# A change to a kernel

A Trainium2 kernel in raw Bass. Each change is traced through the code before it is run; then its result is given, and at the end why.

## The inputs

From the reference program:

~~~python
D_MODEL = 1024
BATCH = 1
SEQ = 2048
DEPTH = 2
N_A_LAYERS = DEPTH // 2
N_B_LAYERS = DEPTH - N_A_LAYERS
ALPHA = (2.0 * DEPTH) ** 0.25
BETA = (8.0 * DEPTH) ** -0.25
LN_EPS = 1e-5
A_HEADS = 4
A_DQK = D_MODEL // 8
A_DV = D_MODEL // 4
A_CHUNK = 64
A_PROJ = 2 * A_HEADS * A_DQK + 2 * A_HEADS * A_DV + 2 * A_HEADS
A_NORM_EPS = 1e-6
B_WINDOWS = (128, 512, 2048)
B_DILATIONS = (1, 4, 16)
B_GROUPS = 3
B_HEADS = 8
B_HEAD_DIM = 64
B_WIDTH = B_HEADS * B_HEAD_DIM
ROPE_THETA = 10000.0
MOE_GROUPS = 4
MOE_EXPERTS_PER_GROUP = 8
MOE_EXPERTS = MOE_GROUPS * MOE_EXPERTS_PER_GROUP
MOE_TOPK = 2
MOE_HIDDEN = D_MODEL // 4
MOE_BLOCK = 128
kernel_name = "yoco_mlstm_dilated_hmoe_deepnorm_adaln"
_drawn_inputs = setup_inputs
def setup_inputs(seed: int = 0) -> dict:
    key = jax.random.key(seed)
    ks = jax.random.split(key, 24)
    f32 = jnp.float32
    d = D_MODEL
    nrm = lambda k, shp: jax.random.normal(k, shp, f32)
    x = nrm(ks[0], (BATCH, SEQ, d))
    c = nrm(ks[1], (BATCH, d))
    offs = jax.random.randint(ks[2], (BATCH, 1), 0, 1024, dtype=jnp.int32)
    positions = (offs + jnp.arange(SEQ, dtype=jnp.int32)[None, :]).astype(jnp.int32)
    ada_w = nrm(ks[3], (DEPTH, d, 6 * d)) * (0.1 * d ** -0.5)
    ada_b = nrm(ks[4], (DEPTH, 6 * d)) * 0.01
    ln_g = 1.0 + 0.02 * nrm(ks[5], (DEPTH, 2, d))
    ln_b = 0.02 * nrm(ks[6], (DEPTH, 2, d))
    a_w_in = nrm(ks[7], (N_A_LAYERS, d, A_PROJ)) * d ** -0.5
    i_bias = 0.1 * nrm(ks[8], (N_A_LAYERS, A_HEADS))
    f_bias = jnp.linspace(3.0, 6.0, A_HEADS, dtype=f32)[None, :] + 0.1 * nrm(ks[9], (N_A_LAYERS, A_HEADS))
    a_b_gate = jnp.concatenate([i_bias, f_bias], axis=-1)
    a_norm_g = 1.0 + 0.02 * nrm(ks[10], (N_A_LAYERS, A_HEADS * A_DV))
    a_w_out = nrm(ks[11], (N_A_LAYERS, A_HEADS * A_DV, d)) * ((A_HEADS * A_DV) ** -0.5 * BETA)
    b_w_kv = nrm(ks[12], (d, 2 * B_GROUPS * B_WIDTH)) * d ** -0.5
    b_w_q = nrm(ks[13], (N_B_LAYERS, d, B_GROUPS * B_WIDTH)) * d ** -0.5
    b_w_o = nrm(ks[14], (N_B_LAYERS, B_WIDTH, d)) * (B_WIDTH ** -0.5 * BETA)
    moe_w_r1 = nrm(ks[15], (DEPTH, d, MOE_GROUPS)) * d ** -0.5
    moe_b_r1 = 0.01 * nrm(ks[16], (DEPTH, MOE_GROUPS))
    moe_w_r2 = nrm(ks[17], (DEPTH, d, MOE_EXPERTS)) * d ** -0.5
    moe_b_r2 = 0.01 * nrm(ks[18], (DEPTH, MOE_EXPERTS))
    moe_w_gate = nrm(ks[19], (DEPTH, MOE_EXPERTS, d, MOE_HIDDEN)) * d ** -0.5
    moe_w_up = nrm(ks[20], (DEPTH, MOE_EXPERTS, d, MOE_HIDDEN)) * d ** -0.5
    moe_w_down = nrm(ks[21], (DEPTH, MOE_EXPERTS, MOE_HIDDEN, d)) * (MOE_HIDDEN ** -0.5 * BETA)
    return {"x": x, "c": c, "positions": positions, "ada_w": ada_w, "ada_b": ada_b,
            "ln_g": ln_g, "ln_b": ln_b, "a_w_in": a_w_in, "a_b_gate": a_b_gate, "a_norm_g": a_norm_g,
            "a_w_out": a_w_out, "b_w_kv": b_w_kv, "b_w_q": b_w_q, "b_w_o": b_w_o,
            "moe_w_r1": moe_w_r1, "moe_b_r1": moe_b_r1, "moe_w_r2": moe_w_r2, "moe_b_r2": moe_b_r2,
            "moe_w_gate": moe_w_gate, "moe_w_up": moe_w_up, "moe_w_down": moe_w_down}
def setup_inputs(seed=0):
    import zlib
    import numpy as np
    out = dict(_drawn_inputs(seed))
    spreads = {}
    factors = {'ada_b': 3.64, 'a_norm_g': 18.5, 'moe_b_r1': 8.0, 'moe_b_r2': 6.613}
    for name, (base, spread) in spreads.items():
        noise = np.random.default_rng([zlib.crc32(name.encode()), seed]).standard_normal(out[name].shape)
        drawn = base * np.exp(spread * noise) if base else spread * noise
        out[name] = __import__('jax').numpy.asarray(drawn.astype(out[name].dtype))
    for name, factor in factors.items():
        out[name] = (out[name] * factor).astype(out[name].dtype)
    return out
~~~

## The kernel

This version passes the check below. Parts that the changes do not touch are left out, as marked.

~~~python
from contextlib import ExitStack
import numpy as np
import concourse.bass as bass
from concourse import mybir
F32 = mybir.dt.float32
F32R = mybir.dt.float32r
I32 = mybir.dt.int32
U32 = mybir.dt.uint32
ALU = mybir.AluOpType
ACT = mybir.ActivationFunctionType
AX_X = mybir.AxisListType.X
ds = bass.ds
P = 128
D = 1024
S = 2048
DEPTH = 2
NT = S // P
KD = D // P
ALPHA = (2.0 * DEPTH) ** 0.25
LN_EPS = 1e-5
AH, DQK, DV = 4, D // 8, D // 4
# ... lines 22 to 26 left out
G, BH, DH = 3, 8, 64
BW = BH * DH
# ... lines 29 to 39 left out
CH = 512
# ... lines 41 to 64 left out
def wait_from(eng, sem, count):
    if not (isinstance(count, int) and count <= 0):
        eng.wait_ge(sem, count)
def skewed(eng, stages):
    most, least = max(lead for _, lead in stages), min(lead for _, lead in stages)
    first = 2 - least + (least % 2)
    last = NT - most - (NT - most - first) % 2
    def step(i, parity, whole):
        for stage, lead in stages:
            if whole or 0 <= i + lead < NT:
                stage(i + lead, (parity + lead) % 2)
    for i in range(-most, first):
        step(i, i % 2, False)
    with eng.Fori(0, (last - first) // 2) as n:
        for j in range(2):
            step(n * 2 + first + j, j, True)
    for i in range(last, NT - least):
        step(i, i % 2, False)
class Phase:
    def __init__(self, nc, name):
        self.nc, self.name, self.stack, self.sems = nc, name, ExitStack(), []
    def sb(self, name, shape, dtype=F32):
        return self.stack.enter_context(self.nc.sbuf_tensor(f"{self.name}_{name}", shape, dtype))
    def ps(self, name, shape, dtype=F32):
        return self.stack.enter_context(self.nc.psum_tensor(f"{self.name}_{name}", shape, dtype))
    def sem(self, name):
        s = self.stack.enter_context(self.nc.semaphore(f"{self.name}_{name}"))
        self.sems.append(s.num)
        return s
# ... lines 94 to 150 left out
def modulation(nc, d):
    NCH = 6 * D // CH
    WB, KP = 4, KD // 2
    with Phase(nc, "mod") as ph:
# ... lines 155 to 162 left out
        c_in, cond_ready, part_ready = ph.sem("c_in"), ph.sem("cond_ready"), ph.sem("part_ready")
        w_in = [ph.sem(f"w_in{j}") for j in range(WB)]
        acc_ready, row_ready = ph.sem("acc_ready"), ph.sem("row_ready")
        stored, waited = [ph.sem(f"stored{j}") for j in range(2)], ph.sem("waited")
# ... lines 167 to 172 left out
        with nc.Block() as block:
            @block.sync
            def _(sp):
                sp.dma_start(c_sb[:, :], d["c"].rearrange("b (p k) -> (b p) k", k=KD)).then_inc(c_in, 16)
                tables.load(sp)
                sp.sem_inc(row_ready, WB)
                def step(n, j):
                    sp.wait_ge(row_ready, n + 1)
                    sp.dma_start(w[:, j, :, :], w_dram[:, :, ds(n * CH, CH)]).then_inc(w_in[j], 16)
                    sp.dma_start(b[:, j, :], d["ada_b"][0:1, ds(n * CH, CH)]).then_inc(w_in[j], 16)
                chunks(sp, step)
                tables.finish(sp)
            @block.scalar
            def _(act):
                act.wait_ge(c_in, 16)
                nc.scalar.activation(cond[:, :], c_sb[:, :], ACT.Silu).then_inc(cond_ready, 1)
                tables.sines(act)
                def step(n, j):
                    act.wait_ge(row_ready, n + (WB + 1))
                    settle(act, waited)
                    act.dma_start(d["mod"][0:1, ds(n * CH, CH)], row[:, j % 2, :]).then_inc(stored[j % 2], 16)
                chunks(act, step)
                for j in range(2):
                    act.wait_ge(stored[j], 16 * NCH // 2 + 16)
            @block.tensor
            def _(pe):
                pe.wait_ge(cond_ready, 1)
                def step(n, j):
                    pe.wait_ge(w_in[j], (n - j) * (32 // WB) + 32)
                    pe.wait_ge(row_ready, n + (WB - 1))
                    out = acc[j % 2][0:1, :]
                    for k in range(KP):
                        nc.tensor.matmul(out, cond[:, k:k + 1], w[:, j, k, :], start=(k == 0), stop=False)
                    pe.wait_ge(part_ready, n + 2)
                    nc.tensor.matmul(out, ones[:, :], part[:, j % 2, :], start=False, stop=True).then_inc(acc_ready, 1)
                chunks(pe, step)
            @block.vector
            def _(dve):
                for j in range(2):
                    dve.sem_inc(stored[j], 16)
# ... lines 213 to 216 left out
                def step(n, j):
# ... lines 218 to 229 left out
                    dve.wait_ge(stored[j % 2], 8 * (n - j % 2) + 16)
# ... lines 231 to 235 left out
def project_qk(nc, d):
    NM = S // MACRO
    NGT = 2 * AH
    WC = 2 * QK + NGT
    RING = AH
    with Phase(nc, "pqk") as ph:
        wst = ph.sb("wst", [P, KD, WC])
        ws = ph.sb("ws", [P, 2, KD, WC], F32R)
# ... lines 244 to 250 left out
        whi_ready, wlo_ready, mm_ready, q_ev, k_ev, g_ev, g_done = (
            ph.sem(s) for s in ("whi_ready", "wlo_ready", "mm_ready", "q_ev", "k_ev", "g_ev", "g_done"))
        b_in, st_q, st_k, st_g, waited = (ph.sem(s) for s in ("b_in", "st_q", "st_k", "st_g", "waited"))
        WK = 2
# ... lines 255 to 264 left out
        with nc.Block() as block:
            @block.sync
            def _(sp):
# ... lines 268 to 273 left out
                def store(m, j):
                    tok = ds(m * MACRO, MACRO)
                    sp.wait_ge(q_ev, AH * m + AH)
                    settle(sp, waited)
                    sp.dma_start(d["qkT"][0:AH, :, tok].rearrange("h p t -> p h t"), out[:, 0:AH, :]).then_inc(st_q, 16)
                    sp.wait_ge(k_ev, AH * m + AH)
                    settle(sp, waited)
                    sp.dma_start(d["qkT"][AH:2 * AH, :, tok].rearrange("h p t -> p h t"), out[:, AH:2 * AH, :]).then_inc(st_k, 16)
                    sp.wait_ge(g_ev, m + 1)
                    settle(sp, waited)
# ... lines 284 to 288 left out
            def _(pe):
                def product(out_bank, cols, j, pieces=None):
                    for k in range(KD):
                        if pieces is not None and k % WK == 0:
                            pe.wait_ge(wlo_ready, pieces + k // WK + 1)
# ... lines 294 to 296 left out
                def step(m, j):
                    pe.wait_ge(hi_ready, m + 1)
                    pe.wait_ge(lo_ready, m + 1)
                    for h in range(2 * AH):
# ... lines 301 to 304 left out
                        product(mm[h % RING][:, :], slice(h * P, (h + 1) * P), j, h // AH * NP if isinstance(m, int) and m == 0 and h % AH == 0 else None).then_inc(mm_ready, 1)
                    wait_from(pe, g_ev, m)
                    product(gt[0:NGT, :], slice(2 * QK, WC), j).then_inc(g_done, 1)
                macros(pe, step)
            @block.scalar
            def _(act):
                def rows_hi(m, j):
                    act.wait_ge(h_in, 16 * m + 16)
                    wait_from(act, g_done, m - 1)
                    nc.scalar.activation(hT[:, j, 0, :, :], full[:, :, :], ACT.Copy).then_inc(hi_ready, 1)
# ... lines 315 to 317 left out
                for g in range(NP):
                    act.wait_ge(wq_in[g], 16)
                    rows = slice(g * WK, (g + 1) * WK)
                    nc.scalar.activation(ws[:, 0, rows, 0:QK], wst[:, rows, 0:QK], ACT.Copy).then_inc(whi_ready, 1)
                rows_hi(0, 0)
                for g in range(NP):
                    act.wait_ge(wk_in[g], 32)
                    rows = slice(g * WK, (g + 1) * WK)
                    nc.scalar.activation(ws[:, 0, rows, QK:WC], wst[:, rows, QK:WC], ACT.Copy).then_inc(whi_ready, 1)
                def step(m, j):
                    if not (isinstance(m, int) and m == NM - 1):
                        act.wait_ge(lo_ready, m + 1)
                        settle(act, waited)
                        load(m + 1)
                        rows_hi(m + 1, 1 - j)
                    for h in range(AH):
# ... lines 334 to 336 left out
                        nc.scalar.activation(out[:, h, :], mm[h][:, :], ACT.Copy).then_inc(q_ev, 1)
                macros(act, step)
            @block.vector
            def _(dve):
                def weights_lo(cut, before):
                    for g in range(NP):
                        dve.wait_ge(whi_ready, before + g + 1)
                        rows = slice(g * WK, (g + 1) * WK)
                        nc.vector.tensor_tensor(ws[:, 1, rows, cut], wst[:, rows, cut], ws[:, 0, rows, cut], ALU.subtract).then_inc(wlo_ready, 1)
                def rows_lo(m, j):
                    dve.wait_ge(hi_ready, m + 1)
                    nc.vector.tensor_tensor(hT[:, j, 1, :, :], full[:, :, :], hT[:, j, 0, :, :], ALU.subtract).then_inc(lo_ready, 1)
# ... lines 349 to 366 left out
def gate_rows(nc, d):
    with Phase(nc, "gr") as ph:
# ... lines 369 to 385 left out
        g_in, c_in, out_done = ph.sem("g_in"), ph.sem("c_in"), ph.sem("out_done")
# ... lines 387 to 390 left out
        with nc.Block() as block:
            @block.sync
            def _(sp):
                sp.dma_start(raw[:, :, :], d["gates"].rearrange("g h t -> h g t")).then_inc(g_in, 16)
                sp.dma_start(ident[:, :], d["consts"][:, C_ID:C_ID + P]).then_inc(c_in, 16)
                sp.dma_start(sel[:, :, :], d["consts"][0:AH, C_SEL:C_SEL + AH * P].rearrange("k (h p) -> k h p", h=AH)).then_inc(c_in, 16)
                sp.wait_ge(rows_ready, 1)
                sp.dma_start(d["rowbm"], rowbm[:, :]).then_inc(out_done, 16)
                sp.wait_ge(cols_done, 1)
                sp.dma_start(d["colq"], colq[:, :, :, :].rearrange("p c q h -> p (c q h)")).then_inc(out_done, 16)
                sp.dma_start(d["decay"], decay[:, :, :, :].rearrange("p a h c -> p (a h c)")).then_inc(out_done, 16)
                sp.wait_ge(out_done, 48)
            @block.scalar
            def _(act):
                act.wait_ge(g_in, 16)
                nc.scalar.activation(t0[:, :], raw[:, 1, :], ACT.Abs)
                act.drain()
                nc.scalar.activation(t0[:, :], t0[:, :], ACT.Exp, scale=-1.0)
                act.drain()
                nc.scalar.activation(t1[:, :], t0[:, :], ACT.Ln, bias=1.0).then_inc(act_done, 1)
                act.wait_ge(dve_done, 1)
                nc.scalar.activation(quant[0:AH, :], u[:, :], ACT.Copy)
                nc.scalar.activation(quant[32:32 + AH, :], m[:, :], ACT.Exp, scale=-1.0)
                act.wait_ge(dve_done, 2)
                nc.scalar.activation(quant[64:64 + AH, :], t1[:, :], ACT.Exp)
                nc.scalar.activation(small[:, 3, :], small[:, 1, :], ACT.Exp)
                act.drain().then_inc(rows_ready, 1)
            @block.vector
            def _(dve):
# ... lines 420 to 433 left out
                nc.vector.tensor_tensor(u[:, :], raw[:, 0, :], b[:, :], ALU.subtract)
                nc.vector.tensor_tensor(rowbm[:, :], b[:, :], m[:, :], ALU.subtract)
# ... lines 436 to 438 left out
                nc.vector.tensor_tensor(chunks(t0[:, :]), chunks(rowbm[:, :]), small[:, 0, :].rearrange("h (c o) -> h c o", o=1).to_broadcast([AH, NT, P]), ALU.add)
                nc.vector.tensor_tensor(chunks(t1[:, :]), chunks(u[:, :]), bm_last.to_broadcast([AH, NT, P]), ALU.add)
# ... lines 441 to 451 left out
            def _(pe):
                pe.wait_ge(c_in, 32)
                pe.wait_ge(rows_ready, 1)
                for c in range(NT):
                    if c >= 4:
                        pe.wait_ge(dve_done, 2 + c - 3)
                    nc.tensor.transpose(tp[c % 4][:, 0, :], quant[:, c * P:(c + 1) * P], ident[:, :]).then_inc(pe_done, 1)
                for h in range(AH):
                    nc.tensor.matmul(dc[:, 0, h, :], sel[:, h, :], small[:, 0, :], start=True, stop=True)
                    ins = nc.tensor.matmul(dc[:, 1, h, :], sel[:, h, :], small[:, 3, :], start=True, stop=True)
                ins.then_inc(pe_done, 1)
def mlstm(nc, d, mw):
    with Phase(nc, "ml") as ph:
# ... lines 465 to 467 left out
        og = ph.sb("og", [P, 2, D])
# ... lines 469 to 471 left out
        decay = ph.sb("decay", [P, 2, AH, NT])
        cq = ph.sb("cq", [P, 2, NQT, AH])
        dk = ph.sb("dk", [P, 2, 2, AH])
# ... lines 475 to 481 stand in the diff
        sc = ph.sb("sc", [P, 2, AH, P])
        qs = ph.sb("qs", [P, 2, AH, P])
# ... lines 484 to 488 left out
        ht = ph.sb("ht", [P, 2, AH, DV])
        stats = ph.sb("stats", [P, AH, 6])
        mv = ph.sb("mv", [P, 2, AH, 2])
        std = ph.sb("std", [P, 2, 3, AH])
# ... lines 493 to 495 left out
        c_in, k_ready = ph.sem("c_in"), ph.sem("k_ready")
        qk_in = [ph.sem(f"qk_in{j}") for j in range(2)]
        v_in = [ph.sem(f"v_in{j}") for j in range(2)]
        og_in = [ph.sem(f"og_in{j}") for j in range(2)]
# ... lines 500 to 506 stand in the diff
            def _(sp):
                def load_qk(c, j):
                    wait_from(sp, sc_ready, c - 1)
                    settle(sp, waited)
# ... lines 511 to 513 left out
                def load_v(c, j):
                    wait_from(sp, upd_ready, c - 1)
                    settle(sp, waited)
                    sp.dma_start(v[:, j, :, :].rearrange("p h e -> p (h e)"), d["vo"][ds(c * P, P), 0:D]).then_inc(v_in[j], 16)
                def load_og(c, j):
                    wait_from(sp, y_ready, c - 1)
                    settle(sp, waited)
                    sp.dma_start(og[:, j, :], d["vo"][ds(c * P, P), D:2 * D]).then_inc(og_in[j], 16)
                def store(c, j):
                    sp.wait_ge(y_ready, c + 1)
                    settle(sp, waited)
                    sp.dma_start(d["y"][ds(c * P, P), :], y[:, j, :]).then_inc(stored[j], 16)
                sp.dma_start(rowbm[:, :], d["rowbm"]).then_inc(c_in, 16)
                sp.dma_start(colq[:, :, :, :].rearrange("p c q h -> p (c q h)"), d["colq"]).then_inc(c_in, 16)
                sp.dma_start(decay[:, :, :, :].rearrange("p a h c -> p (a h c)"), d["decay"]).then_inc(c_in, 16)
# ... lines 529 to 535 stand in the diff
                skewed(sp, [(load_v, 2), (load_qk, 3), (load_og, 0), (load_later, 0), (store, -2)])
                for j in range(2):
# ... lines 538 to 544 stand in the diff
                    wait_from(pe, iw_ready, c)
                    wait_from(pe, kw_ready, c)
                    pe.wait_ge(qk_in[j], 16 * (c - j) + 32)
# ... lines 548 to 554 left out
                def numerators(c, j):
# ... lines 556 to 559 left out
                    wait_from(pe, ht_ready, c)
# ... lines 561 to 568 left out
                    for h in range(AH):
                        ins = nc.tensor.matmul(bU[h // 2][:, h % 2, :], kw[:, j, h, :], v[:, j, h, :], start=True, stop=True)
                    ins.then_inc(upd_ready, 1)
# ... lines 572 to 578 stand in the diff
                    wait_from(act, sc_ready, c)
                    for h in range(AH):
                        ins = nc.scalar.activation(iwb[:, h, :], bR[:, h, :], ACT.Exp, bias=dk[:, j, 0, h:h + 1])
                    ins.then_inc(iw_ready, 1)
                    wait_from(act, upd_ready, c - 1)
                    for h in range(AH):
                        ins = nc.scalar.activation(kw[:, j, h, :], bK[:, h, :], ACT.Copy, scale=cq[:, j, QWS, h:h + 1])
                    ins.then_inc(kw_ready, 1)
                def own_weights(c, j):
                    act.wait_ge(dwin_ready, c + 1)
                    nc.scalar.activation(dw[:, :, :], dw[:, :, :], ACT.Exp).then_inc(dw_ready, 1)
                def root(c, j):
                    act.wait_ge(v_ready, c + 1)
# ... lines 592 to 598 stand in the diff
                skewed(act, [(weights, 1), (own_weights, 1), (divide, 0), (root, -1)])
            @block.vector
            def _(dve):
                nc.vector.memset(C[:, :, :], 0.0)
# ... lines 603 to 609 stand in the diff
                        ins = nc.vector.scalar_tensor_tensor(C[:, h, :], C[:, h, :], dk[:, j, 1, h:h + 1], bU[h // 2][:, h % 2, :], ALU.mult, ALU.add)
                    ins.then_inc(state_ready, 1)
                def columns(c, j):
# ... lines 613 to 626 left out
                def denominators(c, j):
# ... lines 628 to 633 left out
                    nc.vector.reciprocal(rden[:, j, :], den[:, :]).then_inc(rden_ready, 1)
                    nc.vector.tensor_tensor(n[:, :], n[:, :], bD[:, AH:2 * AH], ALU.add)
                def statistics(c, j):
                    dve.wait_ge(ht_ready, c + 1)
                    for h in range(AH):
                        nc.vector.bn_stats(stats[:, h, :], ht[:, j, h, :])
                    dve.drain()
                    for h in range(AH):
                        nc.vector.bn_aggr(mv[:, j, h, :], stats[:, h, :])
                    dve.drain()
                    nc.vector.tensor_scalar(std[:, j, 0, :], mv[:, j, :, 1], A_NORM_EPS, None, ALU.add).then_inc(v_ready, 1)
                def normalise(c, j):
                    dve.wait_ge(std_ready, c + 1)
                    nc.vector.reciprocal(std[:, j, 2, :], std[:, j, 1, :])
                    dve.drain()
                    for h in range(AH):
                        ins = nc.vector.tensor_scalar(ht[:, j, h, :], ht[:, j, h, :], mv[:, j, h, 0:1], std[:, j, 2, h:h + 1], ALU.subtract, ALU.mult)
# ... lines 651 to 667 stand in the diff
        for stage, lead in stages:
            if 0 <= i + lead < NT:
                stage(i + lead, (i + lead) % 2)
class MixerWeights:
    def __init__(self, nc, stack, l):
        self.l, self.K = l, KD if l == 0 else BW // P
        self.w = stack.enter_context(nc.sbuf_tensor(f"mw{l}_w", [P, self.K, D], F32))
# ... lines 675 to 685 stand in the diff
        pool.wait_ge(self.gain_in, 16)
        nc.gpsimd.tensor_scalar(self.gain[:, :], self.gain[:, :], 1.0, None, ALU.add)
        pool.drain()
        for n, (rows, cut) in enumerate(self.pieces):
            pool.wait_ge(self.w_in[n], 16)
            part = self.w[:, rows, cut]
            nc.gpsimd.tensor_tensor(part, part, self.gain[:, cut].rearrange("p (o n) -> p o n", o=1).to_broadcast([P, 2, CH]), ALU.mult).then_inc(self.wg_ready, 1)
def after_mixer(nc, d, l, mw):
    K = KD if l == 0 else BW // P
    W = K * P
    TB = 4
    with Phase(nc, f"am{l}") as ph:
        w, gain, w_in, gain_in, wg_ready, pieces = mw.w, mw.gain, mw.w_in, mw.gain_in, mw.wg_ready, mw.pieces
        ws = ph.sb("ws", [P, 2, K, D], F32R)
# ... lines 700 to 707 left out
        yT = ph.sb("yT", [P, 2, 2, K, P], F32R)
# ... lines 709 to 712 left out
        mv = ph.sb("mv", [P, 2, 2])
        rstd = ph.sb("rstd", [P, 2, 3])
        lg = ph.sb("lg", [P, 2, NR])
        if l:
# ... lines 717 to 721 left out
            og = ph.sb("og", [P, 2, BW])
            og2 = ph.sb("og2", [P, 2, BW])
        ytp = [ph.ps(f"ytp{i}", [P, 4, P]) for i in range(K // 4)]
# ... lines 725 to 727 left out
        (id_in, cols_in, norm_in, wr_in, cols_ready, ones_ready, whi_ready, wlo_ready, ytp_ready, yhi_ready, ylo_ready,
         acc_ready, z_ready, v_ready, std_ready, x1_ready, xtp_ready, hT_ready, lg_acc, lg_ready, waited) = (ph.sem(s) for s in (
             "id_in", "cols_in", "norm_in", "wr_in", "cols_ready", "ones_ready", "whi_ready", "wlo_ready", "ytp_ready",
             "yhi_ready", "ylo_ready", "acc_ready", "z_ready", "v_ready", "std_ready", "x1_ready", "xtp_ready", "hT_ready", "lg_acc", "lg_ready", "waited"))
        acc_used = ph.sem("acc_used")
        y_ready, e_in, e_ready, coef_ready, og2_ready, o_used = (ph.sem(s) for s in ("y_ready", "e_in", "e_ready", "coef_ready", "og2_ready", "o_used"))
# ... lines 734 to 739 left out
        with nc.Block() as block:
# ... lines 741 to 775 left out
            def _(pe):
                pe.wait_ge(id_in, 16)
                pe.wait_ge(ones_ready, 1)
                def y_transposes(c, j):
                    if l:
                        pe.wait_ge(y_ready, c + 1)
# ... lines 782 to 788 left out
                def out_half(c, j, half):
# ... lines 790 to 796 left out
                    for k in range(K):
                        if k % 2 == 0 and c == 0:
                            pe.wait_ge(wlo_ready, half * HALF + k // 2 + 1)
                        for n, (a, b) in enumerate(((0, 0), (0, 1), (1, 0))):
                            ins = nc.tensor.matmul(acc[j][half][:, :], yT[:, j, a, k, :], ws[:, b, k, half * CH:(half + 1) * CH],
                                                   start=(k == 0 and n == 0), stop=(k == K - 1 and n == 2))
# ... lines 803 to 825 left out
            def _(act):
# ... lines 827 to 831 left out
                act.dma_start(norm[:, 0, :], d["ln_g"][l, 0:1, :].to_broadcast([P, D])).then_inc(norm_in, 16)
                act.dma_start(norm[:, 1, :], d["ln_b"][l, 0:1, :].to_broadcast([P, D])).then_inc(norm_in, 16)
                def weights_hi(some):
                    for n in some:
                        rows, cut = pieces[n]
# ... lines 837 to 844 stand in the diff
                def branch_weights(c, j):
                    if c % TB == 0:
                        act.wait_ge(e_in, c // TB + 1)
                        part = coef[:, c // TB % 2, :, :, :]
                        nc.scalar.activation(part, part, ACT.Exp).then_inc(e_ready, 1)
                def third_branch(c, j):
                    q, r = c // TB, c % TB
                    act.wait_ge(coef_ready, q + 1)
                    if c >= 2:
                        act.wait_ge(y_ready, c - 1)
                    for h in range(BH):
                        ins = nc.scalar.activation(og2[:, j, h * DH:(h + 1) * DH], o[:, q % 2, r, 2, h * (DH + 2):h * (DH + 2) + DH], ACT.Copy,
                                                   scale=coef[:, q % 2, r, 2, h:h + 1])
                    ins.then_inc(og2_ready, 1)
                def y_hi(c, j):
# ... lines 860 to 862 left out
                    for i in range(K // 4):
                        ins = nc.scalar.activation(yT[:, j, 0, i * 4:(i + 1) * 4, :], ytp[i][:, :, :], ACT.Copy)
# ... lines 865 to 868 left out
                def modulate(c, j):
# ... lines 870 to 874 left out
                    for k in range(KD):
                        ins = nc.scalar.activation(hT[:, k, :], xtp[k // 4][:, k % 4, :], ACT.Identity,
                                                   bias=cols[:, 0, k:k + 1], scale=cols[:, 1, k:k + 1])
# ... lines 878 to 881 left out
            def _(dve):
# ... lines 883 to 885 left out
                    dve.wait_ge(gain_in, 16)
                    v.tensor_scalar(gain[:, :], gain[:, :], 1.0, None, ALU.add)
                def weights_lo(some):
# ... lines 889 to 895 stand in the diff
                def branch_maxima(c, j):
                    if c % TB:
                        return
# ... lines 899 to 905 left out
                    for g in range(G):
                        ins = v.tensor_tensor(coef[:, q % 2, :, g, :], mx[:, :, :], m[:, :, g, :], ALU.subtract)
# ... lines 908 to 928 left out
                def branches(c, j):
# ... lines 930 to 932 left out
                    for g in range(2):
                        ins = v.tensor_tensor(og[:, g, :].rearrange("p (h e) -> p h e", e=DH), vals[:, g, :, 0:DH],
                                              coef[:, q % 2, r, g, :].rearrange("p (h o) -> p h o", o=1).to_broadcast([P, BH, DH]), ALU.mult)
                    ins.then_inc(o_used, 1)
                    dve.drain()
                    v.tensor_tensor(og[:, 0, :], og[:, 0, :], og[:, 1, :], ALU.add)
# ... lines 939 to 942 left out
                    v.tensor_tensor(y[:, j, :], og[:, 0, :], og2[:, j, :], ALU.add).then_inc(y_ready, 1)
# ... lines 944 to 948 left out
                def total(c, j):
                    dve.wait_ge(x_in[j], 16 * (c // 2) + 16)
                    for half in range(2):
                        cut = slice(half * CH, (half + 1) * CH)
                        dve.wait_ge(acc_ready, 2 * c + half + 1)
                        if l == 0:
                            v.tensor_tensor(z[:, j, cut], acc[j][half][:, :], gain[:, cut], ALU.mult).then_inc(acc_used, 1)
# ... lines 956 to 964 left out
                    v.tensor_scalar(rstd[:, j, 0:1], mv[:, j, 1:2], LN_EPS, None, ALU.add).then_inc(v_ready, 1)
# ... lines 966 to 988 left out
def route(nc, d, l):
    with Phase(nc, f"rt{l}") as ph:
# ... lines 991 to 993 left out
        before = ph.sb("before", [P, P])
        ones = ph.sb("ones", [P, P])
        tokf = ph.sb("tokf", [P, NT])
        rows = ph.sb("rows", [P, P])
# ... lines 998 to 1040 left out
        with nc.Block() as block:
            @block.sync
            def _(sp):
                sp.dma_start(lg[:, :, :], d["lg"].rearrange("(c p) n -> p c n", p=P)).then_inc(in_sem, 16)
                for t, c, n in ((iota, C_EXP, NE), (blk, C_BLK, NBP), (before, C_BEFORE, P), (ones, C_ONES, P), (tokf, C_TOK, NT), (rows, C_ROW, P)):
                    sp.dma_start(t[:, :], d["consts"][:, c:c + n]).then_inc(in_sem, 16)
                sp.wait_ge(dest_ready, 1)
                sp.dma_start(d["dest"], desti[:, :, :].rearrange("p c j -> p (c j)")).then_inc(out_done, 16)
                sp.wait_ge(slot_ready, 2)
                sp.dma_start(d["slots"], sloti[:, :]).then_inc(out_done, 16)
                sp.dma_start(d["slotw"], slotw[:, :]).then_inc(out_done, 16)
                sp.wait_ge(blk_ready, 1)
                sp.dma_start(d["block_e"], bei[0:1, :]).then_inc(out_done, 16)
                sp.wait_ge(out_done, 64)
            @block.scalar
            def _(act):
                act.wait_ge(e_in, 1)
                nc.scalar.activation(eg[:, :, :], eg[:, :, :], ACT.Exp).then_inc(e_out, 1)
                act.wait_ge(d_in, 1)
                nc.scalar.activation(ex[:, :], dif[:, :], ACT.Exp).then_inc(d_out, 1)
            @block.tensor
            def _(pe):
                pe.wait_ge(both_ready, 1)
                nc.tensor.matmul(rank[:, :, :], before[:, :], both[:, :, :], start=True, stop=True)
                nc.tensor.matmul(total[:, :, :], ones[:, :], both[:, :, :], start=True, stop=True).then_inc(rank_ready, 1)
                for n in range(2 * NT):
                    pe.wait_ge(hot_ready, n + 1)
                    ins = nc.tensor.matmul(slot[:, :, :], ohr[:, n, :], ohb[:, n, :, :], start=(n == 0), stop=(n == 2 * NT - 1))
                ins.then_inc(slot_acc, 1)
            @block.vector
            def _(dve):
# ... lines 1072 to 1082 left out
                v.tensor_tensor(eg[:, :, :], lg[:, :, 0:MG], over(gval[:, :, 0], [P, NT, MG]), ALU.subtract).then_inc(e_in, 1)
# ... lines 1084 to 1101 left out
                v.tensor_tensor(dif[:, :], val[:, :, 1], val[:, :, 0], ALU.subtract).then_inc(d_in, 1)
# ... lines 1103 to 1153 left out
                for n in range(2 * NT):
# ... lines 1155 to 1157 left out
                    v.tensor_scalar(ohr[:, n, :], rows[:, :], rowf[:, c, j:j + 1], None, ALU.is_equal).then_inc(hot_ready, 1)
# ... lines 1159 to 1168 left out
def experts(nc, d, l):
    JH = HID // P
    with Phase(nc, f"ex{l}") as ph:
# ... lines 1172 to 1198 left out
        wd_in, stored = ([ph.sem(f"{n}{j}") for j in range(2)] for n in ("wd_in", "stored"))
        whi_ready, wlo_ready = ph.sem("whi_ready"), ph.sem("wlo_ready")
        x_in = d["pool_dma"](f"ex{l}")
        views = [d[n][l].rearrange("e (p k) n -> e p k n", p=P) for n in ("moe_w_gate", "moe_w_up", "moe_w_down")]
        with nc.Block() as block:
# ... lines 1204 to 1231 left out
            def _(pool):
                pool.wait_ge(s_in, 32)
                def step(b, j):
                    if not (isinstance(b, int) and b < 2):
                        pool.wait_ge(htp_ready, b - 1)
                    nc.gpsimd.tensor_copy(tokb[:, j:j + 1], tok[:, ds(b, 1)])
                    pool.drain()
                    nc.gpsimd.indirect_dma_start(out=xg[:, j, :], out_offset=None, in_=d["x1"],
                                                 in_offset=bass.IndirectOffsetOnAxis(ap=tokb[:, j:j + 1], axis=0)).then_inc(x_in[j], 16)
                step(0, 0)
                step(1, 1)
                with pool.Fori(1, (NB - 1) // 2) as i:
                    for j in range(2):
                        step(i * 2 + j, j)
                step(NB - 1, 0)
# ... lines 1247 to 1303 left out
            def _(act):
                act.wait_ge(cols_ready, 1)
                act.wait_ge(w_in, 16)
                def rows(b, j):
# ... lines 1308 to 1346 left out
            def _(dve):
# ... lines 1348 to 1351 left out
                def rows(b, j):
# ... lines 1353 to 1358 left out
                def output(b, j):
# ... lines 1360 to 1362 left out
                    for half in range(2):
                        cut = slice(half * CH, (half + 1) * CH)
# ... lines 1365 to 1452 left out
class Combine:
    def __init__(self, nc, d, l, ph, lead=0, x2_used=None):
# ... lines 1455 to 1462 left out
        self.stats, self.mv, self.rstd = ph.sb("stats", [P, 2, 6]), ph.sb("mv", [P, 2, 2]), ph.sb("rstd", [P, 2, 3])
        self.cb_in, self.ysum_ready, self.y_used, self.v_ready, self.std_ready, self.x2_ready, self.waited = (
            ph.sem(s) for s in ("cb_in", "ysum_ready", "y_used", "v_ready", "std_ready", "x2_ready", "cb_waited"))
        self.x1_in, self.stored = ([ph.sem(f"{n}{j}") for j in range(2)] for n in ("x1_in", "stored"))
# ... lines 1467 to 1505 left out
    def vector_stages(self, dve):
        v, z, stats, mv, rstd, norm = self.nc.vector, self.z, self.stats, self.mv, self.rstd, self.norm
# ... lines 1508 to 1534 left out
def combine(nc, d, l):
    RB = 4
    with Phase(nc, f"cb{l}") as ph:
# ... lines 1538 to 1549 left out
        x1_in, stored = [ph.sem(f"x1_in{j}") for j in range(RB)], [ph.sem(f"stored{j}") for j in range(2)]
# ... lines 1551 to 1553 left out
            def _(sp):
                sp.dma_start(dest[:, :, :].rearrange("p c j -> p (c j)"), d["dest"]).then_inc(dest_in, 16)
                def load(c, j):
                    if c >= RB:
                        sp.wait_ge(z_ready, c - RB + 1)
                    sp.dma_start(x1[:, c % RB, :], d["x1"][c * P:(c + 1) * P, :]).then_inc(x1_in[c % RB], 16)
                def consts(c, j):
                    if c == 0:
                        for n, name in enumerate(("ln_g", "ln_b")):
                            sp.dma_start(norm[:, n, :], d[name][l, 1:2, :].to_broadcast([P, D])).then_inc(norm_in, 16)
                def store(c, j):
                    sp.wait_ge(x2_ready, c + 1)
                    sp.dma_start(d["out"][0][c * P:(c + 1) * P, :], x2[:, j, :]).then_inc(stored[j], 16)
                straight(sp, [(load, 3), (consts, 1), (store, -1)])
                for j in range(2):
                    sp.wait_ge(stored[j], 16 * NT // 2)
            @block.gpsimd
            def _(pool):
                pool.wait_ge(dest_in, 16)
                def gather(c, j):
                    if c >= RB:
                        pool.wait_ge(y_used, c - RB + 1)
                    for n in range(2):
                        nc.gpsimd.indirect_dma_start(out=y[:, c % RB, n, :], out_offset=None, in_=d["ybuf"],
                                                     in_offset=bass.IndirectOffsetOnAxis(ap=dest[:, c, n:n + 1], axis=0)).then_inc(y_in[c % RB], 16)
                straight(pool, [(gather, 0)])
            @block.scalar
            def _(act):
                act.wait_ge(eps_ready, 1)
                def statistics(c, j):
                    act.wait_ge(z_ready, c + 1)
                    nc.scalar.activation(spare[:, :], z[:, j, :], ACT.Identity, accum_out=sums[:, j, 0:1])
                    act.drain()
                    nc.scalar.activation(sums[:, j, 1:2], sums[:, j, 0:1], ACT.Copy, scale=-1.0 / D)
                    act.drain()
                    nc.scalar.activation(spare[:, :], z[:, j, :], ACT.Square, bias=sums[:, j, 1:2], accum_out=sums[:, j, 2:3])
                    act.drain()
                    nc.scalar.activation(sums[:, j, 3:4], sums[:, j, 2:3], ACT.Sqrt, bias=eps[:, :], scale=1.0 / D).then_inc(std_ready, 1)
                straight(act, [(statistics, 0)])
# ... lines 1593 to 1614 left out
def project(nc, d, which):
# ... lines 1616 to 1620 left out
    WC = NBK * CH
    with Phase(nc, f"p{which}") as ph:
        ws = ph.sb("ws", [P, 2, KD, WC], F32R)
        WR, WK = 3, 2
# ... lines 1625 to 1629 left out
        (c_in, cols_ready, whi_ready, wlo_ready, tp_ready, full_ready, hi_ready, lo_ready, mm_ready, ev, roped_ready, rt_ready, rT_ready, csb_ready, waited) = (
            ph.sem(s) for s in ("c_in", "cols_ready", "whi_ready", "wlo_ready", "tp_ready", "full_ready", "hi_ready", "lo_ready", "mm_ready", "ev",
                                "roped_ready", "rt_ready", "rT_ready", "csb_ready", "waited"))
# ... lines 1633 to 1662 left out
        with nc.Block() as block:
# ... lines 1664 to 1756 left out
            def _(act):
                def weights_hi(some):
                    for n in some:
                        rows, cut = pieces[n]
# ... lines 1761 to 1813 left out
            def _(dve):
# ... lines 1815 to 1825 left out
                def weights_lo(some):
                    for n in some:
                        rows, cut = pieces[n]
# ... lines 1829 to 1865 left out
            def _(pool):
                def lo(c, j):
                    pool.wait_ge(hi_ready, c + 1)
                    nc.gpsimd.tensor_tensor(hT[:, j, 1, :, :], full[:, :, :], hT[:, j, 0, :, :], ALU.subtract).then_inc(lo_ready, 1)
                def rope_sums(c, j):
                    pool.wait_ge(ev, G * c + G)
                    wait_from(pool, rt_ready, G * c)
                    r = roped[:, :, :, :, :].rearrange("p g h a e -> p (g h) a e")
                    q = part[:, :, :, :, :].rearrange("p q g h e -> p q (g h) e")
                    nc.gpsimd.tensor_tensor(r[:, :, 0, :], q[:, 0], q[:, 1], ALU.subtract)
                    nc.gpsimd.tensor_tensor(r[:, :, 1, :], q[:, 2], q[:, 3], ALU.add)
                    pool.drain().then_inc(roped_ready, 1)
                if fused:
                    pool.wait_ge(cb.cb_in, 48)
                stages = (cb.pool_stages(pool) if fused else []) + ([(lo, 1)] if modulated else []) + ([(rope_sums, 0)] if roped_out else [])
                if stages:
                    skewed(pool, stages)
def attention(nc, d, mw):
# ... lines 1884 to 1924 left out
    with Phase(nc, "at") as ph:
# ... lines 1926 to 1936 left out
        (c_in, s_ready, m_ready, p_ready, t_ready, pT_act, pT_dve, pv_ready, o_ready) = (
            ph.sem(s) for s in ("c_in", "s_ready", "m_ready", "p_ready", "t_ready", "pT_act", "pT_dve", "pv_ready", "o_ready"))
        in_sem, stored = ([ph.sem(f"{n}{j}") for j in range(2)] for n in ("in", "stored"))
        with nc.Block() as block:
# ... lines 1941 to 1969 left out
            def _(pool):
                mw.fold_gate(nc, pool)
            @block.tensor
            def _(pe):
                pe.wait_ge(c_in, 32)
                def scores(x):
# ... lines 1976 to 1979 left out
                    for jb, hh in ((0, 0), (0, 1), (1, 0), (1, 1)):
                        t0, dil = x.t0[jb], x.dil
                        rows = slice(hh * DH, (hh + 1) * DH)
# ... lines 1983 to 2046 left out
            def _(dve):
                dve.wait_ge(c_in, 32)
                def masks(x):
# ... lines 2050 to 2053 left out
                    for jb, hh in x.units:
                        n = 2 * P if x.prev[jb] else P
                        dve.wait_ge(s_ready, 2 * x.n + hh + 1)
                        nc.vector.tensor_tensor_reduce(out=pr[:, x.n % 2, 2 * hh + jb, 0:n], in0=bs[x.n % 2][hh][:, jb, 0:n], in1=band[:, 2 * P - n:2 * P],
                                                       scale=-DH ** -0.5, scalar=3e38, op0=ALU.add, op1=ALU.min,
# ... lines 2059 to 2073 left out
def trunk(nc, d):
# ... lines 2075 to 2080 left out
    for l in range(DEPTH):
# ... lines 2082 to 2085 left out
        with ExitStack() as stack:
            mw = MixerWeights(nc, stack, l)
# ... lines 2088 to 2125 left out
~~~

## The check

Each version is built for the chip and then run in the instruction-level simulator with its race detector on. The run must end, and the outputs must be finite and agree with the reference within bounds. A version can fail by a data race, a semaphore race, a deadlock, NaN or inf, wrong values, a read of memory that it has not written, or a refusal by the build. The simulator fills memory that was never written with NaN and refuses most reads of bytes that still belong to an earlier tile. The race detector takes semaphore waits and drains, with what follows from them, as order. Queue order serves between TensorE's matmuls and transposes, except in the row-tile case below; on another engine it does not order a compute instruction's write after an earlier compute instruction's read, whatever the distance. It also counts as data races, when nothing orders them, two engines on one PSUM bank and 32-partition quadrant, reads included; two matmuls from different row tiles of one tiling mode into one bank and quadrant; and two Pool instructions in which different Q7 cores both read or both write the same 16 partitions, the cores being counted from each operand's start partition. A wait on an engine's compute instruction covers its earlier compute instructions. Most reads of SBUF or PSUM bytes last written under another tensor's name are refused, padding included.

## Change 1, to the kernel above

~~~diff
--- before.py
+++ after.py
@@ -475,7 +475,6 @@
         sel = ph.sb("sel", [AH, AH, P])
         ident = ph.sb("ident", [P, P])
         causal = ph.sb("causal", [P, P])
-        ng = ph.sb("ng", [P, D])
         ones = ph.sb("ones", [P, 1])
         dw = ph.sb("dw", [P, AH, P])
         iwb = ph.sb("iwb", [P, AH, P])
@@ -500,7 +499,7 @@
         stored = [ph.sem(f"stored{j}") for j in range(2)]
         scores_ready, dwin_ready, dw_ready, iw_ready, kw_ready = (ph.sem(x) for x in ("scores_ready", "dwin_ready", "dw_ready", "iw_ready", "kw_ready"))
         sc_ready, num_ready, upd_ready, state_ready = (ph.sem(x) for x in ("sc_ready", "num_ready", "upd_ready", "state_ready"))
-        rden_ready, ht_ready, hn_ready, ng_done, y_ready, waited = (ph.sem(x) for x in ("rden_ready", "ht_ready", "hn_ready", "ng_done", "y_ready", "waited"))
+        rden_ready, ht_ready, hn_ready, y_ready, waited = (ph.sem(x) for x in ("rden_ready", "ht_ready", "hn_ready", "y_ready", "waited"))
         cq_ready, v_ready, std_ready = ph.sem("cq_ready"), ph.sem("v_ready"), ph.sem("std_ready")
         with nc.Block() as block:
             @block.sync
@@ -529,7 +528,6 @@
                 sp.dma_start(sel[:, :, :], d["consts"][0:AH, C_SEL:C_SEL + AH * P].rearrange("k (h p) -> k h p", h=AH)).then_inc(c_in, 16)
                 sp.dma_start(ident[:, :], d["consts"][:, C_ID:C_ID + P]).then_inc(c_in, 16)
                 sp.dma_start(causal[:, :], d["consts"][:, C_CAUSAL:C_CAUSAL + P]).then_inc(c_in, 16)
-                sp.dma_start(ng[:, :], d["a_norm_g"][0:1, :].to_broadcast([P, D])).then_inc(c_in, 16)
                 def load_later(c, j):
                     if isinstance(c, int) and c == 0:
                         mw.load(sp, d)
@@ -538,7 +536,7 @@
                     sp.wait_ge(stored[j], 16 * NT // 2)
             @block.tensor
             def _(pe):
-                pe.wait_ge(c_in, 16 * 7)
+                pe.wait_ge(c_in, 16 * 6)
                 pe.wait_ge(k_ready, 1)
                 def scores(c, j):
                     wait_from(pe, sc_ready, c)
@@ -572,7 +570,7 @@
                 skewed(pe, [(scores, 1), (numerators, 0)])
             @block.scalar
             def _(act):
-                act.wait_ge(c_in, 16 * 7)
+                act.wait_ge(c_in, 16 * 6)
                 def weights(c, j):
                     act.wait_ge(cq_ready, c + 1)
                     act.wait_ge(scores_ready, c + 1)
@@ -592,7 +590,7 @@
                     nc.scalar.activation(std[:, j, 1, :], std[:, j, 0, :], ACT.Sqrt).then_inc(std_ready, 1)
                 def divide(c, j):
                     act.wait_ge(rden_ready, c + 1)
-                    wait_from(act, ng_done, c - 1)
+                    wait_from(act, y_ready, c - 1)
                     for h in range(AH):
                         ins = nc.scalar.activation(ht[:, j, h, :], bN[h // 2][:, h % 2, :], ACT.Copy, scale=rden[:, j, h:h + 1])
                     ins.then_inc(ht_ready, 1)
@@ -603,7 +601,7 @@
                 nc.vector.memset(n[:, :], 0.0)
                 nc.vector.memset(ones[:, :], 1.0)
                 dve.drain().then_inc(k_ready, 1)
-                dve.wait_ge(c_in, 16 * 7)
+                dve.wait_ge(c_in, 16 * 6)
                 def state(c, j):
                     dve.wait_ge(upd_ready, c + 1)
                     for h in range(AH):
@@ -651,17 +649,10 @@
                     ins.then_inc(hn_ready, 1)
                 def gate(c, j):
                     dve.wait_ge(og_in[j], 8 * (c - j) + 16)
-                    dve.wait_ge(ng_done, c + 1)
-                    nc.vector.tensor_tensor(y[:, j, :], y[:, j, :], og[:, j, :], ALU.mult).then_inc(y_ready, 1)
+                    wait_from(dve, stored[j], 8 * (c - j))
+                    dve.wait_ge(hn_ready, c + 1)
+                    nc.vector.tensor_tensor(y[:, j, :], ht[:, j, :, :].rearrange("p h e -> p (h e)"), og[:, j, :], ALU.mult).then_inc(y_ready, 1)
                 skewed(dve, [(statistics, -1), (own_logs, 1), (gate, -2), (weigh, 1), (denominators, 0), (state, 0), (columns, 2), (normalise, -1)])
-            @block.gpsimd
-            def _(pool):
-                pool.wait_ge(c_in, 16 * 7)
-                def norm_gain(c, j):
-                    pool.wait_ge(hn_ready, c + 1)
-                    wait_from(pool, stored[j], 8 * (c - j))
-                    nc.gpsimd.tensor_tensor(y[:, j, :], ht[:, j, :, :].rearrange("p h e -> p (h e)"), ng[:, :], ALU.mult).then_inc(ng_done, 1)
-                skewed(pool, [(norm_gain, -1)])
 def straight(eng, stages):
     most, least = max(lead for _, lead in stages), min(lead for _, lead in stages)
     for i in range(-most, NT - least):
@@ -675,11 +666,16 @@
         self.gain = stack.enter_context(nc.sbuf_tensor(f"mw{l}_gain", [P, D], F32))
         self.pieces = [(slice(k, k + 2), slice(half * CH, (half + 1) * CH)) for half in range(2) for k in range(0, self.K, 2)]
         self.w_in = [stack.enter_context(nc.semaphore(f"mw{l}_w_in{n}")) for n in range(len(self.pieces))]
+        if l == 0:
+            self.ng = stack.enter_context(nc.sbuf_tensor("mw0_ng", [P, self.K], F32))
+            self.ng_in = stack.enter_context(nc.semaphore("mw0_ng_in"))
         self.gain_in = stack.enter_context(nc.semaphore(f"mw{l}_gain_in"))
         self.wg_ready = stack.enter_context(nc.semaphore(f"mw{l}_wg_ready"))
     def load(self, sp, d):
         w_dram = (d["a_w_out"] if self.l == 0 else d["b_w_o"])[0].rearrange("(p k) n -> p k n", k=self.K)
         sp.dma_start(self.gain[:, :], d["mod"][self.l:self.l + 1, 2 * D:3 * D].to_broadcast([P, D])).then_inc(self.gain_in, 16)
+        if self.l == 0:
+            sp.dma_start(self.ng[:, :], d["a_norm_g"][0].rearrange("(p k) -> p k", k=self.K)).then_inc(self.ng_in, 16)
         for n, (rows, cut) in enumerate(self.pieces):
             sp.dma_start(self.w[:, rows, cut], w_dram[:, rows, cut]).then_inc(self.w_in[n], 16)
     def fold_gate(self, nc, pool):
@@ -837,8 +833,11 @@
                         if l:
                             act.wait_ge(wg_ready, n + 1)
                         else:
+                            act.wait_ge(mw.ng_in, 16)
                             act.wait_ge(w_in[n], 16)
-                        nc.scalar.activation(ws[:, 0, rows, cut], w[:, rows, cut], ACT.Copy).then_inc(whi_ready, 1)
+                            nc.scalar.activation(ws[:, 0, rows.start, cut], w[:, rows.start, cut], ACT.Copy, scale=mw.ng[:, rows.start:rows.start + 1])
+                            rows = slice(rows.start + 1, rows.stop)
+                        nc.scalar.activation(ws[:, 0, rows, cut], w[:, rows, cut], ACT.Copy, scale=1.0 if l else mw.ng[:, rows]).then_inc(whi_ready, 1)
                 def rest_of_weights(c, j):
                     if c == 0 and l == 0:
                         weights_hi(range(HALF, 2 * HALF))
@@ -889,7 +888,12 @@
                     for n in some:
                         rows, cut = pieces[n]
                         dve.wait_ge(whi_ready, n + 1)
-                        v.tensor_tensor(ws[:, 1, rows, cut], w[:, rows, cut], ws[:, 0, rows, cut], ALU.subtract).then_inc(wlo_ready, 1)
+                        if l:
+                            v.tensor_tensor(ws[:, 1, rows, cut], w[:, rows, cut], ws[:, 0, rows, cut], ALU.subtract).then_inc(wlo_ready, 1)
+                        else:
+                            for k in range(rows.start, rows.stop):
+                                ins = v.scalar_tensor_tensor(ws[:, 1, k, cut], w[:, k, cut], mw.ng[:, k:k + 1], ws[:, 0, k, cut], ALU.mult, ALU.subtract)
+                            ins.then_inc(wlo_ready, 1)
                 def rest_of_weights(c, j):
                     if c == 0 and l == 0:
                         weights_lo(range(HALF, 2 * HALF))
~~~

### Trace

**Step 1. The hunks in order.**
- `mlstm` loses the buffer `ng` [P, D], 4096 bytes per partition.
- The semaphore `ng_done` goes; `y_ready` stays.
- One DMA on `c_in` goes, the broadcast of `a_norm_g`.
- PE, ACT and DVE now wait for `16 * 6` on `c_in`.
- `divide` waits on `y_ready` instead of `ng_done`, with the same count `c - 1`.
- `gate` waits on `og_in`, `stored` and `hn_ready`, and writes `y` from `ht` and `og`. The Pool block goes.
- `MixerWeights` gains `ng` [P, 8] and `ng_in` for layer 0, and one DMA in `load`.
- `weights_hi` for layer 0 scales two rows separately by columns of `mw.ng`.
- `weights_lo` for layer 0 uses `scalar_tensor_tensor` per row.

**Step 2. Does the count on `c_in` still match?**
The DMAs that remain are `rowbm`, `colq`, `decay`, `sel`, `ident` and `causal`. Six times 16 is 96, which equals `16 * 6`. The fourth waiter was Pool, which is gone. No waiter can be short, and none passes before all six have landed.

**Step 3. What went away with the Pool block?**
Its waits were `c_in`, `hn_ready` at c + 1 and `stored[j]` at `8 * (c - j)`. Its increment was `ng_done`. The waits on `hn_ready` and `stored[j]` now stand in `gate`, and the two printed users of `ng_done` are changed. Other uses could only stand in omitted lines.

**Step 4. Is `y[:, j, :]` free when `gate` writes it?**
For c = 0 and 1 the count is 0 and `wait_from` emits nothing; the slots are fresh. For c = 2, j = 0 the count is 16, so the store of chunk 0 has landed. For c = 15, j = 1 the count is 112, seven stores of odd chunks, the last being chunk 13. In the loop DVE has leads from 2 to -2, so `first` is 4 and `last` is 14; `gate` takes c = n*2 + 2 + j with parity j, and `c - j` is n*2 + 2. The count is right on every trip. Store c + 2 is issued only after `gate(c + 2)`, which has waited on store c, so two stores never share a `stored[j]` in flight. The earlier DVE write of the slot is ordered by the same wait.

**Step 5. Is `ht` complete when `gate` reads it?**
`normalise` ends with `ins.then_inc(hn_ready, 1)` on its last of four instructions. The Trainium skill's VectorE page warns that the pipeline flush does not make a same-engine read after write safe, so a wait is needed. `dve.wait_ge(hn_ready, c + 1)` supplies it. At DVE trip i, `gate(i - 2)` needs `normalise(i - 2)`, which ran at trip i - 1, so the engine does not wait on its own future.

**Step 6. Can ACT overwrite `ht` too early?**
`divide(c)` writes `ht[:, c % 2]`, last read by `gate(c - 2)`. That gate raises `y_ready` to c - 1, exactly the count in `wait_from(act, y_ready, c - 1)`. For c = 0 and 1 nothing is emitted; for c = 2 the count is 1, from `gate(0)`; for c = 15 it is 14, from `gate(13)`.

**Step 7. Does the later release close a cycle?**
ACT trip i reaches `divide(i)`, which needs `rden_ready` i + 1 and `y_ready` i - 1. On DVE trip i the order is `statistics(i-1)`, `own_logs(i+1)`, `gate(i-2)`, `weigh(i+1)`, `denominators(i)`. Thus `gate(i-2)` precedes the `denominators(i)` that `divide(i)` already awaited.
`gate(i-2)` itself needs `og` chunk i - 2, loaded at SP trip i - 2, and store i - 4, also at SP trip i - 2. SP trip i - 2 ends with that store, whose `y_ready` i - 3 comes from DVE trip i - 2. With i = 8: gate 6 needs `og` 6 (SP trip 6) and store 4 (SP trip 6), which needs gate 4 at DVE trip 6. Everything points backward; there is no cycle.

**Step 8. Did `ng_done` carry order for other buffers?**
`mv[:, j]` and `std[:, j]` are rewritten by `statistics(c + 2)` after `ht_ready` c + 3, which follows `divide(c + 2)`, which waits on `gate(c)`, which waits on `normalise(c)`. The chain has one more link but still covers the reads. `root(c + 2)` follows `divide(c + 2)` on ACT with that knowledge too. `og` is released by `y_ready` as before.

**Step 9. Is the fold the same mathematics?**
Before, y was `ht * ng * og`, then multiplied by `a_w_out`. Scaling column f of y equals scaling row f of the weight. The weight is viewed as `"(p k) n -> p k n"` and the gain as `"(p k) -> p k"` with the same K = 8, so `ng[p, k]` is feature 8p + k, the row in `w[p, k, :]`. The layer gate `gain` still multiplies output columns in `total`. The values agree.

**Step 10. Rows and operands in `weights_hi`.**
A piece such as rows 2 to 4 first writes row 2 with `ng[:, 2:3]`, then `rows` becomes 3 to 4 and row 3 is written with `ng[:, 3:4]`, a [P, 1] operand. Every piece has two rows, so nothing is skipped. For layer 1 `rows` is untouched and the scale is 1.0, so `mw.ng` is never evaluated. The ScalarE page of the Trainium skill gives per-partition pointer operands for scale, and `third_branch` uses Copy with one.

**Step 11. `weights_lo` and its order.**
The instruction computes w * ng - hi into the low half, with hi the rounded product, so the split holds. All inputs are in SBUF and start at partition 0. DVE reads `mw.ng` without its own wait on `ng_in`; is that a race? ACT waits on `ng_in` before its activations, `whi_ready` is raised on the second one, and DVE waits `whi_ready` at n + 1. That covers the first activation and the DMA. `wlo_ready` is still raised once per piece, on the last instruction, so PE's counts hold.

**Step 12. Who writes `mw0_ng`, and is its semaphore clean?**
`load` runs at the static c = 0 of `load_later` in `mlstm`, before `after_mixer`; one DMA brings `ng_in` to 16. The SBUF growth is 32 bytes, and `mlstm` loses 4096. How the `mw` semaphores are cleared between layers stands in omitted lines; nothing printed shows `ng_in` treated wrongly.

**Step 13. Weighing.**
No printed line yields a fault. The riskiest new access is the DVE `gate` write of `y` from `ht`; `wait_from(dve, stored[j], 8 * (c - j))` and `dve.wait_ge(hn_ready, c + 1)` close it. The residual doubt is the unseen clearing of `ng_in`. The forecast is a pass.

Verdict before the run: it passes the check (chance of passing: 85 in 100).

### Result

The version passed the check. It also gave the right result on a Trainium2 chip.

## Why change 1 passed

A near version failed with a data race:

~~~text
RaceCondition: Single-core race (core 0)
READ(ml_ht) without proper synchronization with prior op WRITE(ml_ht) which is DVE instruction #697, but this READ is only synchronized with DVE instructions through #696.
Prior Instruction I-4052 : DVE TensorScalarPtr out=[dt.float32@ml_ht_set+1024:[[2048, 128], [1, 256]]] in=[dt.float32@ml_ht_set+1024:[[2048, 128], [1, 256]], dt.float32@ml_mv_set+8:[[16, 128], [1, 1]], dt.float32@ml_std_set+20:[[24, 128], [1, 1]]] op0=AluOpType.subtract reverse0=False op1=AluOpType.mult reverse1=False apply_transpose=False is_tensor_scalar_addr=False is_scalar_tensor_tensor=False is_tensor_tensor_scan=False negate_second_output=False 
[cut]
~~~

From that version to this one:

~~~diff
--- before.py
+++ after.py
@@ -500,5 +500,5 @@
         scores_ready, dwin_ready, dw_ready, iw_ready, kw_ready = (ph.sem(x) for x in ("scores_ready", "dwin_ready", "dw_ready", "iw_ready", "kw_ready"))
         sc_ready, num_ready, upd_ready, state_ready = (ph.sem(x) for x in ("sc_ready", "num_ready", "upd_ready", "state_ready"))
-        rden_ready, ht_ready, y_ready, waited = (ph.sem(x) for x in ("rden_ready", "ht_ready", "y_ready", "waited"))
+        rden_ready, ht_ready, hn_ready, y_ready, waited = (ph.sem(x) for x in ("rden_ready", "ht_ready", "hn_ready", "y_ready", "waited"))
         cq_ready, v_ready, std_ready = ph.sem("cq_ready"), ph.sem("v_ready"), ph.sem("std_ready")
         with nc.Block() as block:
@@ -646,8 +646,10 @@
                     dve.drain()
                     for h in range(AH):
-                        nc.vector.tensor_scalar(ht[:, j, h, :], ht[:, j, h, :], mv[:, j, h, 0:1], std[:, j, 2, h:h + 1], ALU.subtract, ALU.mult)
+                        ins = nc.vector.tensor_scalar(ht[:, j, h, :], ht[:, j, h, :], mv[:, j, h, 0:1], std[:, j, 2, h:h + 1], ALU.subtract, ALU.mult)
+                    ins.then_inc(hn_ready, 1)
                 def gate(c, j):
                     dve.wait_ge(og_in[j], 8 * (c - j) + 16)
                     wait_from(dve, stored[j], 8 * (c - j))
+                    dve.wait_ge(hn_ready, c + 1)
                     nc.vector.tensor_tensor(y[:, j, :], ht[:, j, :, :].rearrange("p h e -> p (h e)"), og[:, j, :], ALU.mult).then_inc(y_ready, 1)
                 skewed(dve, [(statistics, -1), (own_logs, 1), (gate, -2), (weigh, 1), (denominators, 0), (state, 0), (columns, 2), (normalise, -1)])
~~~

The weakest place is the read of `ht` in `gate`. `normalise` writes `ht[:, j, h, :]` on the Vector engine, and `gate` now reads it there; before the change, Pool stood between them, waiting on `hn_ready` and raising `ng_done`. The line that keeps it right is `dve.wait_ge(hn_ready, c + 1)`, fed by `ins.then_inc(hn_ready, 1)` on the last of four `tensor_scalar` instructions.

The near version lacks both. Its message names as writer a `TensorScalarPtr` on `ml_ht_set+1024`. With `ml_mv_set+8` and `ml_std_set+20`, read as element offsets, that is slot j = 1, head 0. The reader is not printed; it is likely `gate`.

The chunk is likely 15. For chunks 0 to 14, `statistics(c + 1)`, with its `dve.drain()` calls, runs between `normalise(c)` and `gate(c)`. In trip 17 `statistics` has no chunk 16, so `gate(15)` follows `normalise(15)` with no drain between.

The rule comes from the message and the VectorE page of the Trainium skill: queue order and the pipeline flush do not make a same-engine read after write safe. The near version on a chip: not run.

The fold itself is exact algebra: `ng[p, k]` and `w[p, k, :]` use the same `(p k)` split.

The trace in hindsight. The forecast was right. Step 5 decided it: it named the same-engine read after write and closed it with `dve.wait_ge(hn_ready, c + 1)`, the line whose absence the near version's message shows. It did not notice that only `gate(15)` lacks the drains of a later `statistics`.

One remark in step 8 is false: the chain has no extra link, because `gate` with `y_ready` takes the place of `norm_gain` with `ng_done`, so it is as long as before. The step's conclusion holds.

Recounted: six DMAs give 96; chunk 15 waits for 112, seven stores; `first` is 4 and `last` 14; `ng` takes 32 bytes against 4096 removed.

Step 12 left the clearing of `ng_in` to omitted lines, and step 3 other uses of `ng_done`. The pass settles both for this version in the simulator; the chip run also gave the right result.

To carry over. When a stage on another engine is removed and its consumer then reads a Vector result on the Vector engine itself, check for a semaphore wait or drain between writer and reader, and trace the last trip, where neighbouring stages that supplied drains no longer run.
